# A change to a kernel

A Trainium2 kernel in Tile for eight cores. Each change is traced through the code before it is run; then its result is given, and at the end why.

## The inputs

From the reference program:

~~~python
D_MODEL = 1024
BATCH = 1
SEQ = 512
DEPTH = 2
SB_HEADS = 4
SB_HEAD_DIM = 64
Q_BLOCK = 128
RET_HEADS = 4
RET_QK_DIM = 64
RET_V_DIM = 128
RET_CHUNK = 128
ROPE_BASE = 10000.0
POOL_GROUPS = 4
POOL_GROUP_DIM = 64
POOL_WINDOWS = (2, 4, 8, 16)
N_BRANCHES = 3
D_FF = 2816
EPS = 1e-6
SB_W = SB_HEADS * SB_HEAD_DIM
RET_QK_W = RET_HEADS * RET_QK_DIM
RET_V_W = RET_HEADS * RET_V_DIM
POOL_W = POOL_GROUPS * POOL_GROUP_DIM
SPLITS = (SB_W, SB_W, SB_W, RET_QK_W, RET_QK_W, RET_V_W, RET_V_W, POOL_W, N_BRANCHES * D_MODEL)
D_IN = SB_W * 3 + RET_QK_W * 2 + RET_V_W * 2 + POOL_W + N_BRANCHES * D_MODEL
kernel_name = "hybrid_sb_retention_pool_macaron"
_drawn_inputs = setup_float32
def setup_float32(seed: int = 0) -> dict:
    key = jax.random.key(0)
    ks = jax.random.split(key, 20)
    def w(k, shape, fan_in):
        return jax.random.normal(k, shape, jnp.float32) * (fan_in ** -0.5)
    def gain(k, shape):
        return 1.0 + 0.02 * jax.random.normal(k, shape, jnp.float32)
    return {
        "x": jax.random.normal(ks[0], (BATCH, SEQ, D_MODEL), jnp.float32),
        "g_ffn1": gain(ks[1], (DEPTH, D_MODEL)),
        "w1_ffn1": w(ks[2], (DEPTH, D_MODEL, D_FF), D_MODEL),
        "w3_ffn1": w(ks[3], (DEPTH, D_MODEL, D_FF), D_MODEL),
        "w2_ffn1": w(ks[4], (DEPTH, D_FF, D_MODEL), D_FF),
        "g_mix": gain(ks[5], (DEPTH, D_MODEL)),
        "w_in": w(ks[6], (DEPTH, D_MODEL, D_IN), D_MODEL),
        "w_branch_sb": w(ks[7], (DEPTH, SB_W, D_MODEL), SB_W),
        "w_branch_ret": w(ks[8], (DEPTH, RET_V_W, D_MODEL), RET_V_W),
        "w_branch_pool": w(ks[9], (DEPTH, POOL_W, D_MODEL), POOL_W),
        "w_pool": w(ks[10], (DEPTH, POOL_GROUPS, POOL_GROUP_DIM, POOL_GROUP_DIM), POOL_GROUP_DIM),
        "pool_scale": gain(ks[11], (DEPTH, POOL_W)),
        "w_out": w(ks[12], (DEPTH, D_MODEL, D_MODEL), D_MODEL),
        "g_ffn2": gain(ks[13], (DEPTH, D_MODEL)),
        "w1_ffn2": w(ks[14], (DEPTH, D_MODEL, D_FF), D_MODEL),
        "w3_ffn2": w(ks[15], (DEPTH, D_MODEL, D_FF), D_MODEL),
        "w2_ffn2": w(ks[16], (DEPTH, D_FF, D_MODEL), D_FF),
        "g_final": gain(ks[17], (D_MODEL,)),
    }
def setup_float32(seed=0):
    import zlib
    import numpy as np
    out = dict(_drawn_inputs(seed))
    spreads = {}
    factors = {'g_ffn1': 4.123, 'pool_scale': 20.561, 'g_ffn2': 30.424, 'g_final': 23.808, 'g_mix': 3.659}
    for name, (base, spread) in spreads.items():
        noise = np.random.default_rng([zlib.crc32(name.encode()), seed]).standard_normal(out[name].shape)
        drawn = base * np.exp(spread * noise) if base else spread * noise
        out[name] = __import__('jax').numpy.asarray(drawn.astype(out[name].dtype))
    for name, factor in factors.items():
        out[name] = (out[name] * factor).astype(out[name].dtype)
    return out
def setup_inputs():
    return {k: jnp.asarray(v).astype(jnp.bfloat16) for k, v in setup_float32(0).items()}
~~~

## The kernel

This version passes the check below. Lines that stand in the diff are not repeated here, as marked.

~~~python
import numpy as np
import ml_dtypes
import concourse.bass as bass
from concourse import mybir
BF = mybir.dt.bfloat16
F32 = mybir.dt.float32
AF = mybir.ActivationFunctionType
OP = mybir.AluOpType
GROUPS = [list(range(8))]
MESH = ("core_a", "core_b", "hbm")
D = 1024
S = 512
L = 2
NC = 2
CH = S // NC
OT = CH // 8
NB = CH // 128
FF = 352
FT = [(0, 128), (128, 128), (256, 96)]
EPS = 1e-6
def input_shard_spec():
    return {
        "w1_ffn1": (None, None, MESH), "w3_ffn1": (None, None, MESH), "w2_ffn1": (None, MESH, None),
        "w1_ffn2": (None, None, MESH), "w3_ffn2": (None, None, MESH), "w2_ffn2": (None, MESH, None),
        "w_branch_sb": (None, None, MESH), "w_branch_ret": (None, None, MESH), "w_branch_pool": (None, None, MESH),
        "w_out": (None, MESH, None),
    }
def tables():
    half = 32
    inv = 10000.0 ** (-np.arange(half) / half)
    pos = np.arange(S)
    ang = pos[:, None] * inv[None, :]
    cos = np.concatenate([np.cos(ang), np.cos(ang)], 1).T
    sin = np.concatenate([np.sin(ang), np.sin(ang)], 1).T
    kt = np.zeros((4, 128, 2, S), np.float32)
    qt = np.zeros((8, 128, 2, NC, 128), np.float32)
    for h in range(4):
        lg = np.log(1.0 - 2.0 ** (-5.0 - h))
        dec = np.exp(pos * lg)
        kt[h, :64, 0] = 1.0
        kt[h, 64:, 0] = cos / dec / 8.0
        kt[h, 64:, 1] = sin / dec / 8.0
        for p in range(2):
            for c in range(NC):
                t = c * CH + p * 128 + np.arange(128)
                qt[2 * h + p, :64, 0, c] = 0.125
                qt[2 * h + p, 64:, 0, c] = cos[:, t] * dec[t]
                qt[2 * h + p, 64:, 1, c] = sin[:, t] * dec[t]
    msk = np.zeros((2, 128, 4, 128), np.float32)
    pool = np.zeros((8, 128, 5, 128), np.float32)
    kk, qq = np.arange(128)[:, None], np.arange(128)[None, :]
    for p in range(2):
        for j in range(2):
            dq = p * 128 + qq - (j * 128 + kk)
            msk[p, :, j] = np.where(dq > 0, 0.0, -1e30)
            msk[p, :, 2 + j] = np.where(dq >= 0, 1.0, 0.0)
        for g, win in enumerate((2, 4, 8, 16)):
            for i, (c, blk) in enumerate([(0, 0), (0, 1), (1, 1), (1, 2), (1, 3)]):
                t = c * CH + p * 128 + qq
                s = blk * 128 + kk
                cnt = np.minimum(t + 1, win)
                pool[2 * g + p, :, i] = np.where((s <= t) & (s > t - win), 1.0 / cnt, 0.0) - (s == t)
    swap = np.zeros((128, 128), np.float32)
    for i in range(32):
        swap[96 + i, 64 + i] = -1.0
        swap[64 + i, 96 + i] = 1.0
    sel = np.zeros((128, 16), np.float32)
    for i in range(128):
        sel[i, i % 16] = 1.0
    sel2 = np.zeros((128, NB, OT), np.float32)
    for i in range(128):
        for b in range(NB):
            sel2[i, b, b * 16 + i % 16] = 1.0
    tri = np.where(kk > qq, -1.0, 0.0)
    cb = np.concatenate([swap, tri, np.eye(128), sel, sel2.reshape(128, -1)], 1)
    return kt, qt, msk, pool, cb.astype(np.float32)
def kernel(tc, ins, outs):
    nc = tc.nc
    out = outs[0]
    b16 = ml_dtypes.bfloat16
    kt_np, qt_np, msk_np, pool_np, cb_np = tables()
    NCB = cb_np.shape[1]
    kt_d = nc.inline_tensor(kt_np.reshape(4, 128, 2 * S), name="kt_tab")
    qt_d = nc.inline_tensor(qt_np.reshape(8, 128, 2 * NC * 128), name="qt_tab")
    mp_np = np.concatenate([np.stack([msk_np[i % 2] for i in range(8)]), pool_np], 2)
    mp_d = nc.inline_tensor(mp_np.reshape(8, 128, 9 * 128).astype(b16), name="mp_tab")
    cb_d = nc.inline_tensor(cb_np.astype(b16), name="cb_tab")
    id_d = nc.inline_tensor(np.eye(128, dtype=np.float32), name="id_tab")
    from contextlib import ExitStack
    with ExitStack() as st:
        wp = st.enter_context(tc.sbuf_pool(name="wp", bufs=1))
# ... lines 92 to 98 stand in the diff
        nc.scalar.preload_act_table_set("natural_log_exp_and_others")
        xrow = wp.tile([NC * OT, D], BF, name="xrow")
        for c in range(NC):
            dma(out=xrow[c * OT:(c + 1) * OT, :], in_=ins["x"][0, bass.ds(c * CH + pid * OT, OT), :])
        cb = wp.tile([128, NCB], BF, name="cb")
        dma(out=cb[:], in_=cb_d[:, :])
        swap, tri, ident = cb[:, 0:128], cb[:, 128:256], cb[:, 256:384]
        sel = cb[:, 384:400]
        sel2 = cb[:, 400:400 + NB * OT].rearrange("p (b t) -> p b t", b=NB)
        gains = wp.tile([48, 128], BF, name="gains")
        for i, n in enumerate(("g_ffn1", "g_mix", "g_ffn2")):
            dma(out=gains[16 * i:16 * i + 16, :], in_=ins[n][:, :].rearrange("l (a b) -> (l a) b", b=128))
        ones = wp.tile([128, 128], BF, name="ones")
        nc.vector.memset(ones[:], 1.0)
        nones = wp.tile([128, 128], BF, name="nones")
        nc.vector.memset(nones[:], -1.0)
        epsb = wp.tile([128, 2], F32, name="epsb")
        nc.vector.memset(epsb[:, 0:1], EPS)
        nc.vector.memset(epsb[:, 1:2], 1.0)
# ... lines 118 to 188 stand in the diff
        xT = [wp.tile([128, 8, OT], F32, name=f"xT{c}") for c in range(NC)]
        Q = [wp.tile([128, 2, 128], BF, name=f"Q{c}") for c in range(NC)]
        for c in range(NC):
            nc.gpsimd.memset(Q[c][:], 0.0)
        kTs = [[wp.tile([128, CH], BF, name=f"kT{l}{c}") for c in range(NC)] for l in range(L)]
        vNs = [[[wp.tile([128, 256], BF, name=f"vN{l}{c}{b}") for b in range(NB)] for c in range(NC)] for l in range(L)]
        shared = [t[:] for t in hT + yT] + [t[:] for r in rcv for t in r]
        nsem = NC * (3 * L * NB + 3 * L + L + 1)
        cc = st.enter_context(tc.collective(replica_groups=GROUPS, shared_outs=shared, sems=nsem))
        sems = iter(cc.sems)
        def bcast(dst, src, **kw):
# ... lines 200 to 252 stand in the diff
        def by_block(t):
# ... lines 254 to 274 stand in the diff
            h = hT[c]
# ... lines 276 to 296 stand in the diff
            r2 = sp.tile([128, CH], F32, name="r2", bufs=1)
            nc.vector.tensor_tensor(r1[:], kp[:, 0, :], ktab[:, 0, t0], OP.mult)
            nc.vector.tensor_tensor(r2[:], kp[:, 1, :], ktab[:, 1, t0], OP.mult)
            nc.vector.tensor_tensor(kT[:], r1[:], r2[:], OP.add)
            q1 = sp.tile([128, 128], F32, name="q1", bufs=1)
            q2 = sp.tile([128, 128], F32, name="q2", bufs=1)
            nc.vector.tensor_tensor(q1[:], qg[:, 0, :], qtab[:, 0, c, :], OP.mult)
            nc.vector.tensor_tensor(q2[:], qg[:, 2, :], qtab[:, 1, c, :], OP.mult)
            nc.vector.tensor_tensor(Q[c][0:64, 0, :], q1[0:64], q2[0:64], OP.add)
            nc.vector.tensor_tensor(Q[c][64:128, 1, :], q1[64:128], q2[64:128], OP.add)
# ... lines 307 to 404 stand in the diff
            yps = []
# ... lines 406 to 414 stand in the diff
            nc.vector.tensor_tensor(sm[:], acc[:, 0:1], acc[:, 1:2], OP.add)
            nc.scalar.activation(sm[:], sm[:], AF.Ln, scale=1.0 / D, bias=eps1[:OT])
            nc.scalar.activation(sm[:], sm[:], AF.Exp, scale=-0.5)
            o = sp.tile([OT, D], BF, name="o", bufs=1)
            for n in range(2):
                sl = slice(n * 512, (n + 1) * 512)
                nc.vector.scalar_tensor_tensor(o[:, sl], yps[n][:OT, :], sm[:], gfin[:, sl], OP.mult, OP.mult)
            na = 128 // OT
            fin = hT[c][:].rearrange("p r k t -> p r (k t)")
            bcast(fin, o[:], repeat="R t (a f) -> S (a t) R f", sizes={"a": na})
# ... lines 425 to 446 stand in the diff
~~~

## The check

Each version is built for the chip and then run in the instruction-level simulator with its race detector on. The run must end, and the outputs must be finite and agree with the reference within bounds. A version can fail by a data race, a semaphore race, a deadlock, NaN or inf, wrong values, a read of memory that it has not written, or a refusal by the build. The simulator fills memory that was never written with NaN and refuses most reads of bytes that still belong to an earlier tile. Tile gives a tile its slot at its first write; tiles of one tag take their slots in the order in which the code first writes them, while other ready work may be reordered; a deadlock over slots is found when the kernel is built.

## Change 1, to the kernel above

~~~diff
--- before.py
+++ after.py
@@ -92,7 +92,8 @@
         sp = st.enter_context(tc.sbuf_pool(name="sp", bufs=2))
         ps = st.enter_context(tc.psum_pool(name="ps", bufs=1))
         pid = nc.sync.partition_id()
-        hh = nc.sync.snap(pid // 2)
+        pida = nc.scalar.partition_id()
+        ha = nc.scalar.snap(pida // 2)
         pidv = nc.vector.partition_id()
         parv = nc.vector.snap(pidv % 2)
         dma = nc.sync.dma_start
@@ -118,71 +119,70 @@
         eps1 = epsb[:, 0:1]
         one1 = epsb[:, 1:2]
         W = [dict() for _ in range(L)]
+        adma = nc.scalar.dma_start
+        def ffn_tiles(l, f):
+            W[l][f"f{f}"] = (wp.tile([128, 8, FF], BF, name=f"w1_{l}{f}"), wp.tile([128, 8, FF], BF, name=f"w3_{l}{f}"),
+                             wp.tile([128, 3, D], BF, name=f"w2_{l}{f}"))
         def load_ffn(l, f):
-            w1 = wp.tile([128, 8, FF], BF, name=f"w1_{l}{f}")
-            w3 = wp.tile([128, 8, FF], BF, name=f"w3_{l}{f}")
-            w2 = wp.tile([128, 3, D], BF, name=f"w2_{l}{f}")
-            for t, n in ((w1, "w1"), (w3, "w3")):
-                src = ins[f"{n}_ffn{f}"][l].rearrange("(k p) n -> p k n", p=128)
-                for k0 in (0, 4):
-                    dma(out=t[:, k0:k0 + 4, :], in_=src[:, k0:k0 + 4, :])
+            w1, w3, w2 = W[l][f"f{f}"]
+            for k0 in (0, 4):
+                for t, n in ((w1, "w1"), (w3, "w3")):
+                    src = ins[f"{n}_ffn{f}"][l].rearrange("(k p) n -> p k n", p=128)
+                    yield 1.2, adma(out=t[:, k0:k0 + 4, :], in_=src[:, k0:k0 + 4, :])
             src = ins[f"w2_ffn{f}"][l]
-            dma(out=w2[:, 0:2, :], in_=src[0:256, :].rearrange("(k p) n -> p k n", p=128))
-            dma(out=w2[0:96, 2, :], in_=src[256:352, :])
-            W[l][f"f{f}"] = (w1, w3, w2)
-        def load_mix(l):
-            w = ins["w_in"][l].rearrange("(k p) n -> p k n", p=128)
-            wk = wp.tile([128, 8, 128], BF, name=f"wk{l}")
-            wv = wp.tile([128, 8, 256], BF, name=f"wv{l}")
-            wq = wp.tile([128, 8, 256], BF, name=f"wq{l}")
-            wg = wp.tile([128, 3, 8, 128], BF, name=f"wg{l}")
-            dma(out=wk[:, :, 0:64], in_=w[:, :, bass.ds(256 + hh * 64, 64)])
-            dma(out=wk[:, :, 64:128], in_=w[:, :, bass.ds(1024 + hh * 64, 64)])
-            dma(out=wv[:, :, 0:64], in_=w[:, :, bass.ds(512 + hh * 64, 64)])
-            dma(out=wv[:, :, 64:128], in_=w[:, :, bass.ds(2304 + hh * 64, 64)])
-            dma(out=wv[:, :, 128:256], in_=w[:, :, bass.ds(1280 + hh * 128, 128)])
-            dma(out=wq[:, :, 0:64], in_=w[:, :, bass.ds(hh * 64, 64)])
-            dma(out=wq[:, :, 64:128], in_=w[:, :, bass.ds(768 + hh * 64, 64)])
-            dma(out=wq[:, :, 128:256], in_=w[:, :, bass.ds(1792 + hh * 128, 128)])
-            for b in range(3):
-                dma(out=wg[:, b], in_=w[:, :, bass.ds(2560 + b * D + pid * 128, 128)])
-            wb = wp.tile([128, 12, 128], BF, name=f"wb{l}")
+            for k in range(2):
+                yield 0.73, adma(out=w2[:, k, :], in_=src[k * 128:(k + 1) * 128, :])
+            yield 0.73, adma(out=w2[0:96, 2, :], in_=src[256:352, :])
+        def mix_tiles(l):
+            t = (wp.tile([128, 8, 128], BF, name=f"wk{l}"), wp.tile([128, 8, 256], BF, name=f"wv{l}"),
+                 wp.tile([128, 8, 256], BF, name=f"wq{l}"), wp.tile([128, 3, 8, 128], BF, name=f"wg{l}"),
+                 wp.tile([128, 12, 128], BF, name=f"wb{l}"), wp.tile([128, D], BF, name=f"wo{l}"),
+                 wp.tile([128, 128], BF, name=f"wpl{l}"), wp.tile([128, 1], F32, name=f"psc{l}"))
+            wb, wpl = t[4], t[6]
             nc.gpsimd.memset(wb[64:128, 0:4, :], 0.0)
             nc.gpsimd.memset(wb[0:64, 8:12, :], 0.0)
-            dma(out=wb[0:64, 0:4, :], in_=ins["w_branch_sb"][l].rearrange("(h p) n -> p h n", p=64))
-            dma(out=wb[:, 4:8, :], in_=ins["w_branch_ret"][l].rearrange("(h p) n -> p h n", p=128))
-            dma(out=wb[64:128, 8:12, :], in_=ins["w_branch_pool"][l].rearrange("(h p) n -> p h n", p=64))
-            wo = wp.tile([128, D], BF, name=f"wo{l}")
-            dma(out=wo[:], in_=ins["w_out"][l])
-            wpl = wp.tile([128, 128], BF, name=f"wpl{l}")
             nc.gpsimd.memset(wpl[:], 0.0)
-            dma(out=wpl[64:128, 64:128], in_=ins["w_pool"][l, bass.ds(hh, 1)].rearrange("o c e -> (o c) e"))
+            W[l]["mix"] = t
+        def load_mix(l):
+            wk, wv, wq, wg, wb, wo, wpl, psc = W[l]["mix"]
+            w = ins["w_in"][l].rearrange("(k p) n -> p k n", p=128)
+            yield 0.73, adma(out=wk[:, :, 0:64], in_=w[:, :, bass.ds(256 + ha * 64, 64)])
+            yield 0.73, adma(out=wk[:, :, 64:128], in_=w[:, :, bass.ds(1024 + ha * 64, 64)])
+            yield 0.73, adma(out=wq[:, :, 0:64], in_=w[:, :, bass.ds(ha * 64, 64)])
+            yield 0.73, adma(out=wq[:, :, 64:128], in_=w[:, :, bass.ds(768 + ha * 64, 64)])
+            yield 1.46, adma(out=wq[:, :, 128:256], in_=w[:, :, bass.ds(1792 + ha * 128, 128)])
+            yield 0.73, adma(out=wv[:, :, 0:64], in_=w[:, :, bass.ds(512 + ha * 64, 64)])
+            yield 0.73, adma(out=wv[:, :, 64:128], in_=w[:, :, bass.ds(2304 + ha * 64, 64)])
+            yield 1.46, adma(out=wv[:, :, 128:256], in_=w[:, :, bass.ds(1280 + ha * 128, 128)])
+            if l == 0:
+                yield 0.73, adma(out=ktab[:].rearrange("p a b -> p (a b)"), in_=kt_d[bass.ds(ha, 1)].rearrange("o p f -> (o p) f"))
+                yield 0.5, adma(out=qtab[:].rearrange("p a b c -> p (a b c)"), in_=qt_d[bass.ds(pida, 1)].rearrange("o p f -> (o p) f"))
+                yield 0.9, adma(out=mp[:].rearrange("p a b -> p (a b)"), in_=mp_d[bass.ds(pida, 1)].rearrange("o p f -> (o p) f"))
+            yield 0.1, adma(out=wpl[64:128, 64:128], in_=ins["w_pool"][l, bass.ds(ha, 1)].rearrange("o c e -> (o c) e"))
             pscb = wp.tile([128, 1], BF, name=f"pscb{l}")
-            psc = wp.tile([128, 1], F32, name=f"psc{l}")
-            dma(out=pscb[64:128, :], in_=ins["pool_scale"][l, bass.ds(hh * 64, 64)].rearrange("(p o) -> p o", o=1))
+            yield 0.1, adma(out=pscb[64:128, :], in_=ins["pool_scale"][l, bass.ds(ha * 64, 64)].rearrange("(p o) -> p o", o=1))
             nc.gpsimd.tensor_copy(psc[64:128, :], pscb[64:128, :])
-            W[l]["mix"] = (wk, wv, wq, wg, wb, wo, wpl, psc)
-        load_ffn(0, 1)
+            for b in range(3):
+                yield 1.46, adma(out=wg[:, b], in_=w[:, :, bass.ds(2560 + b * D + pida * 128, 128)])
+            yield 0.4, adma(out=wb[0:64, 0:4, :], in_=ins["w_branch_sb"][l].rearrange("(h p) n -> p h n", p=64))
+            yield 0.73, adma(out=wb[:, 4:8, :], in_=ins["w_branch_ret"][l].rearrange("(h p) n -> p h n", p=128))
+            yield 0.4, adma(out=wb[64:128, 8:12, :], in_=ins["w_branch_pool"][l].rearrange("(h p) n -> p h n", p=64))
+            yield 0.73, adma(out=wo[:], in_=ins["w_out"][l])
+        def load_last():
+            yield 0.2, adma(out=identf[:], in_=id_d[:, :])
+            yield 0.2, adma(out=gfin[:], in_=ins["g_final"][:].rearrange("(o n) -> o n", o=1).broadcast_to([OT, D]))
+        for l in range(L):
+            ffn_tiles(l, 1)
+            mix_tiles(l)
+            ffn_tiles(l, 2)
         ktab = wp.tile([128, 2, S], F32, name="ktab")
         qtab = wp.tile([128, 2, NC, 128], F32, name="qtab")
         mp = wp.tile([128, 9, 128], BF, name="mp")
-        load_mix(0)
-        dma(out=ktab[:].rearrange("p a b -> p (a b)"), in_=kt_d[bass.ds(hh, 1)].rearrange("o p f -> (o p) f"))
-        dma(out=qtab[:].rearrange("p a b c -> p (a b c)"), in_=qt_d[bass.ds(pid, 1)].rearrange("o p f -> (o p) f"))
-        dma(out=mp[:].rearrange("p a b -> p (a b)"), in_=mp_d[bass.ds(pid, 1)].rearrange("o p f -> (o p) f"))
+        identf = wp.tile([128, 128], F32, name="identf")
+        gfin = wp.tile([OT, D], BF, name="gfin")
         neg, caus, band = mp[:, 0:2, :], mp[:, 2:4, :], mp[:, 4:9, :]
-        load_ffn(0, 2)
-        load_ffn(1, 1)
-        load_mix(1)
-        load_ffn(1, 2)
-        identf = wp.tile([128, 128], F32, name="identf")
-        dma(out=identf[:], in_=id_d[:, :])
-        gfin = wp.tile([OT, D], BF, name="gfin")
-        dma(out=gfin[:], in_=ins["g_final"][:].rearrange("(o n) -> o n", o=1).broadcast_to([OT, D]))
         gp = ps.tile([128, 512], F32, name="gp", tag="sm", bufs=2)
-        nc.tensor.matmul(gp[:, 0:48], gains[:], ident[0:48, 0:48], start=True, stop=True)
         gT = wp.tile([128, 6, 8], F32, name="gT")
-        nc.vector.tensor_copy(gT[:].rearrange("p a b -> p (a b)"), gp[:, 0:48])
         hT = [wp.tile([128, 8, 8, OT], BF, name=f"hT{c}") for c in range(NC)]
         rcv = [[wp.tile([128, D], BF, name=f"rcv{c}{b}") for b in range(NB)] for c in range(NC)]
         yT = [wp.tile([128, 8, 2, 128], BF, name=f"yT{c}") for c in range(NC)]
@@ -200,53 +200,80 @@
             s = next(sems)
             inc = cc.remote_dma_broadcast_einops(dst, src, remote_sem=s, **kw)
             cc.wait_inc(s, inc, acquire=[dst])
+        clock = [0.0]
+        def mm(o, lhs, rhs, start, stop):
+            n = 1
+            for d in rhs.shape[1:]:
+                n *= d
+            clock[0] += max(0.03, n / 1950.0 + 0.003)
+            nc.tensor.matmul(o, lhs, rhs, start=start, stop=stop)
+        def run(streams):
+            live = [dict(g=g, ready=r, rank=0, i=i) for i, (g, r) in enumerate(streams)]
+            last = None
+            while live:
+                now = [s for s in live if s["ready"] <= clock[0] + 1e-9]
+                if not now:
+                    clock[0] = min(s["ready"] for s in live)
+                    continue
+                s = min(now, key=lambda s: (s["rank"], s is not last, s["i"]))
+                try:
+                    d, s["rank"] = next(s["g"])
+                    s["ready"] = clock[0] + d
+                    if s["rank"] == 1:
+                        last = s
+                except StopIteration:
+                    live.remove(s)
+        HEAVY, LIGHT, FILL = 1, 0, 2
+        done = {}
+        def until(key):
+            while key not in done:
+                yield 0.1, LIGHT
         def norm_send(c, gi):
             x = xT[c]
-            sq = sp.tile([128, 8, OT], BF, name="sq")
+            sq = sp.tile([128, 8, OT], BF, name=f"sq{c}", bufs=1)
             nc.scalar.activation(sq[:], x[:], AF.Square)
-            xg = sp.tile([128, 8, OT], F32, name="xg")
+            xg = sp.tile([128, 8, OT], F32, name=f"xg{c}", bufs=1)
             nc.vector.tensor_tensor(xg[:], x[:], gT[:, gi, :].unsqueeze(2).broadcast_to([128, 8, OT]), OP.mult)
+            yield 0.7, LIGHT
             ss = ps.tile([128, 512], F32, name="ss", tag="sm", bufs=2)
             for k in range(8):
-                nc.tensor.matmul(ss[:, 0:OT], ones[:], sq[:, k, :], start=k == 0, stop=k == 7)
+                mm(ss[:, 0:OT], ones[:], sq[:, k, :], k == 0, k == 7)
             lg = sp.tile([128, OT], F32, name="lg")
             nc.scalar.activation(lg[:], ss[:, 0:OT], AF.Ln, scale=1.0 / D, bias=eps1)
             rs = sp.tile([128, OT], F32, name="rs")
             nc.scalar.activation(rs[:], lg[:], AF.Exp, scale=-0.5)
-            hs = sp.tile([128, 8, OT], BF, name="hs")
+            hs = sp.tile([128, 8, OT], BF, name=f"hs{c}", bufs=1)
             nc.vector.tensor_tensor(hs[:], xg[:], rs[:].unsqueeze(1).broadcast_to([128, 8, OT]), OP.mult)
             bcast(hT[c][:], hs[:], repeat="R p k t -> S p R k t")
+            yield 3.2, HEAVY
         def start(c):
             xp = ps.tile([128, 512], F32, name="xp", tag="sm", bufs=2)
             xv = xp[:, 0:8 * OT].rearrange("p (k t) -> p k t", k=8)
             for k in range(8):
-                nc.tensor.matmul(xv[:, k, :], xrow[:, k * 128:(k + 1) * 128], ident[0:NC * OT, c * OT:(c + 1) * OT], start=True, stop=True)
+                mm(xv[:, k, :], xrow[:, k * 128:(k + 1) * 128], ident[0:NC * OT, c * OT:(c + 1) * OT], True, True)
             nc.vector.tensor_copy(xT[c][:], xv)
-            norm_send(c, 0)
+            yield from norm_send(c, 0)
         def reduce_norm(c, gi):
             rp = ps.tile([128, 512], F32, name="rp", tag="sm", bufs=2)
             rv = rp[:, 0:8 * OT].rearrange("p (k t) -> p k t", k=8)
             for b in range(NB):
                 for k in range(8):
-                    nc.tensor.matmul(rv[:, k, b * 16:b * 16 + 16], rcv[c][b][:, k * 128:(k + 1) * 128], sel, start=True, stop=True)
+                    mm(rv[:, k, b * 16:b * 16 + 16], rcv[c][b][:, k * 128:(k + 1) * 128], sel, True, True)
             nc.vector.tensor_tensor(xT[c][:], xT[c][:], rv, OP.add)
-            norm_send(c, gi)
-        def sigmoid(src, n, name, parts=128):
-            e = sp.tile([128, n], F32, name=name + "e", tag="sge%d" % n)
-            nc.scalar.activation(e[:parts], src, AF.Exp, scale=-1.0)
-            nc.scalar.activation(e[:parts], e[:parts], AF.Ln, bias=one1[:parts])
-            nc.scalar.activation(e[:parts], e[:parts], AF.Exp, scale=-1.0)
-            return e
+            yield from norm_send(c, gi)
+        def sigmoid(e, src):
+            nc.scalar.activation(e, src, AF.Exp, scale=-1.0)
+            nc.scalar.activation(e, e, AF.Ln, bias=one1[:e.shape[0]])
+            nc.scalar.activation(e, e, AF.Exp, scale=-1.0)
         def send_partial(c, b, lhs, w, ks):
             snd = sp.tile([128, D], BF, name="snd", bufs=2)
-            for n in range(2):
-                yp = ps.tile([128, 512], F32, name="yp", tag="mm", bufs=4)
-                for i, (lt, rt) in enumerate(zip(lhs, w)):
-                    nc.tensor.matmul(yp[:], lt, rt[:, n * 512:(n + 1) * 512], start=i == 0, stop=i == ks - 1)
-                if n == 0:
-                    nc.scalar.activation(snd[:, 0:512], yp[:], AF.Copy)
-                else:
-                    nc.vector.tensor_copy(snd[:, 512:1024], yp[:])
+            yps = [ps.tile([128, 512], F32, name="yp", tag="mm", bufs=4) for n in range(2)]
+            for part in ((range(ks - 1), [ks - 1]) if ks > 1 else ([0],)):
+                for n in range(2):
+                    for i in part:
+                        mm(yps[n][:], lhs[i], w[i][:, n * 512:(n + 1) * 512], i == 0, i == ks - 1)
+            nc.scalar.activation(snd[:, 0:512], yps[0][:], AF.Copy)
+            nc.vector.tensor_copy(snd[:, 512:1024], yps[1][:])
             bcast(rcv[c][b][:], snd[:], rearrange="R (S t) f -> S (R t) f", sizes={"t": 16})
         def own_order(t):
             return t.rearrange("p (r b t) -> p r b t", b=NB, t=16)
@@ -254,21 +281,31 @@
             return t.rearrange("p b (r t) -> p r b t", t=16)
         def ffn(l, f, c):
             w1, w3, w2 = W[l][f"f{f}"]
-            u = sp.tile([128, 3, NB, 128], BF, name="u")
+            u = sp.tile([128, 3, NB, 128], BF, name=f"u{c}", bufs=1)
+            pend = None
+            def tail(j, m, a, s, ab):
+                nc.vector.scalar_tensor_tensor(a[:m], a[:m], 0.5, s[:m], OP.mult, OP.mult)
+                nc.vector.tensor_tensor(by_block(u[:m, j]), own_order(a[:m]), own_order(ab[:m, 1, :]), OP.mult)
             for j, (o, m) in enumerate(FT):
                 ab = ps.tile([128, 2, CH], F32, name="ab", tag="mm", bufs=4)
+                a = sp.tile([128, CH], F32, name=f"a{c}")
+                s = sp.tile([128, CH], F32, name=f"s{c}")
                 for i, w in enumerate((w1, w3)):
                     for k in range(8):
-                        nc.tensor.matmul(ab[:m, i, :].rearrange("p (r t) -> p r t", t=OT), w[:, k, o:o + m], hT[c][:, :, k, :], start=k == 0, stop=k == 7)
-                a = sp.tile([128, CH], F32, name="a")
-                nc.vector.tensor_scalar(a[:m], ab[:m, 0, :], -40.0, None, OP.max)
-                s = sigmoid(a[:m], CH, "ff", m)
-                t = a
-                nc.vector.scalar_tensor_tensor(t[:m], a[:m], 0.5, s[:m], OP.mult, OP.mult)
-                nc.vector.tensor_tensor(by_block(u[:m, j]), own_order(t[:m]), own_order(ab[:m, 1, :]), OP.mult)
+                        mm(ab[:m, i, :].rearrange("p (r t) -> p r t", t=OT), w[:, k, o:o + m], hT[c][:, :, k, :], k == 0, k == 7)
+                    if i == 0:
+                        nc.vector.tensor_scalar(a[:m], ab[:m, 0, :], -40.0, None, OP.max)
+                        sigmoid(s[:m], a[:m])
+                        if pend:
+                            tail(*pend)
+                        yield 0, HEAVY
+                pend = (j, m, a, s, ab)
+                yield (0.4 if j == 2 else 0), HEAVY
+            tail(*pend)
             for b in range(NB):
                 send_partial(c, b, [u[:m, j, b, :] for j, (o, m) in enumerate(FT)],
                              [w2[:m, j, :] for j, (o, m) in enumerate(FT)], 3)
+                yield (0 if b == 0 else 2.3), (HEAVY if b == 0 else LIGHT)
         def mix_a(l, c):
             wk, wv, wq, wg, wb, wo, wpl, psc = W[l]["mix"]
             nkb = NB * (c + 1)
@@ -276,21 +313,24 @@
             hc = sp.tile([128, 8, NB, 128], BF, name="hc", bufs=1)
             for b in range(NB):
                 nc.vector.tensor_copy(hc[:, :, b, :].rearrange("p k (r t) -> p r k t", t=OT), h[:, 4 * b:4 * b + 4, :, :])
+            kp = ps.tile([128, 2, CH], F32, name="kp", tag="mm", bufs=4)
+            for k in range(8):
+                mm(kp[:, 0, :].rearrange("p (r t) -> p r t", t=OT), wk[:, k, :], h[:, :, k, :], k == 0, k == 7)
+            kraw = sp.tile([128, CH], BF, name="kraw", bufs=1)
+            nc.scalar.activation(kraw[:], kp[:, 0, :], AF.Copy)
             myh = sp.tile([128, 8, 128], BF, name="myh", bufs=1)
             nc.vector.tensor_copy(myh[:], hc[:, :, bass.ds(parv, 1), :].rearrange("p k o t -> p k (o t)"))
-            kp = ps.tile([128, 2, CH], F32, name="kp", tag="mm", bufs=4)
-            for k in range(8):
-                nc.tensor.matmul(kp[:, 0, :].rearrange("p (r t) -> p r t", t=OT), wk[:, k, :], h[:, :, k, :], start=k == 0, stop=k == 7)
-            kraw = sp.tile([128, CH], BF, name="kraw", bufs=1)
-            nc.scalar.activation(kraw[:], kp[:, 0, :], AF.Copy)
             qg = ps.tile([128, 4, 128], F32, name="qg", tag="mm", bufs=4)
             for i in range(2):
                 for k in range(8):
-                    nc.tensor.matmul(qg[:, i, :], wq[:, k, i * 128:(i + 1) * 128], myh[:, k, :], start=k == 0, stop=k == 7)
-            qraw = sp.tile([128, 128], BF, name="qraw", bufs=1)
-            nc.scalar.activation(qraw[:], qg[:, 0, :], AF.Copy)
-            nc.tensor.matmul(kp[:, 1, :], swap, kraw[:], start=True, stop=True)
-            nc.tensor.matmul(qg[:, 2, :], swap, qraw[:], start=True, stop=True)
+                    mm(qg[:, i, :], wq[:, k, i * 128:(i + 1) * 128], myh[:, k, :], k == 0, k == 7)
+                if i == 0:
+                    qraw = sp.tile([128, 128], BF, name="qraw", bufs=1)
+                    nc.scalar.activation(qraw[:], qg[:, 0, :], AF.Copy)
+            gm = sp.tile([128, 128], F32, name=f"gm{c}", bufs=1)
+            nc.vector.tensor_scalar(gm[:], qg[:, 1, :], -40.0, None, OP.max)
+            mm(kp[:, 1, :], swap, kraw[:], True, True)
+            mm(qg[:, 2, :], swap, qraw[:], True, True)
             kT = kTs[l][c]
             t0 = slice(c * CH, (c + 1) * CH)
             r1 = sp.tile([128, CH], F32, name="r1", bufs=1)
@@ -307,98 +347,103 @@
             vp = ps.tile([128, NB, 256], F32, name="vp", tag="mm", bufs=4)
             for b in range(NB):
                 for k in range(8):
-                    nc.tensor.matmul(vp[:, b, :], hc[:, k, b, :], wv[:, k, :], start=k == 0, stop=k == 7)
-                if b == 0:
-                    nc.scalar.activation(vNs[l][c][b][:], vp[:, b, :], AF.Copy)
-                else:
-                    nc.vector.tensor_copy(vNs[l][c][b][:], vp[:, b, :])
+                    mm(vp[:, b, :], hc[:, k, b, :], wv[:, k, :], k == 0, k == 7)
+                nc.scalar.activation(vNs[l][c][b][:], vp[:, b, :], AF.Copy)
+            done["kv", l, c] = 1
+            yield 0, LIGHT
+            if c:
+                yield from until(("kv", l, c - 1))
             kTa = [kTs[l][j // NB][:, (j % NB) * 128:(j % NB) * 128 + 128] for j in range(nkb)]
             vN = [vNs[l][j // NB][j % NB] for j in range(nkb)]
             zz = ps.tile([128, 4, 2, 128], F32, name="zz", tag="at", bufs=1)
             for j in range(nkb):
                 d = j - (nkb - 2)
-                nc.tensor.matmul(zz[:, j].rearrange("p a b -> p (a b)"), kTa[j], Q[c][:].rearrange("p a b -> p (a b)"), start=True, stop=d < 0)
+                mm(zz[:, j].rearrange("p a b -> p (a b)"), kTa[j], Q[c][:].rearrange("p a b -> p (a b)"), True, d < 0)
                 if d >= 0:
-                    nc.tensor.matmul(zz[:, j, 0, :], ident, neg[:, d, :], start=False, stop=True)
+                    mm(zz[:, j, 0, :], ident, neg[:, d, :], False, True)
             z = zz[:, 0:nkb, 0, :]
             e = sp.tile([128, 4, 128], F32, name="e", bufs=1)
             ev = e[:, 0:nkb, :]
             nc.scalar.activation(ev, z, AF.Abs)
             nc.scalar.activation(ev, ev, AF.Exp, scale=-1.0)
             nc.scalar.activation(ev, ev, AF.Ln, bias=one1)
+            pr = sp.tile([128, 4, 128], BF, name="pr", bufs=1)
+            if nkb > 2:
+                nc.vector.tensor_copy(pr[:, 0:nkb - 2, :], zz[:, 0:nkb - 2, 1, :])
+            nc.vector.tensor_tensor(pr[:, nkb - 2:nkb, :], zz[:, nkb - 2:nkb, 1, :], caus, OP.mult)
+            yield 0.9, LIGHT
+            yp = ps.tile([128, 4, 128], F32, name="yq", tag="sm", bufs=2)
+            for j in range(nkb):
+                mm(yp[:, 1, :], vN[j][:, 128:256], pr[:, j, :], j == 0, j == nkb - 1)
+            ys = sp.tile([128, 2, 128], BF, name="ys")
+            pb = [(0, 0), (1, 1)] if c == 0 else [(2, 1), (3, 2), (4, 3)]
+            for i, (t, j) in enumerate(pb):
+                mm(yp[:, 2, :], vN[j][:, 0:128], band[:, t, :], i == 0, i == len(pb) - 1)
             spl = sp.tile([128, 4, 128], BF, name="spl", bufs=1)
             nc.vector.scalar_tensor_tensor(spl[:, 0:nkb, :], z, 0.0, ev, OP.max, OP.add)
             lb = sp.tile([128, 4, 128], F32, name="lb", bufs=1)
             nc.vector.scalar_tensor_tensor(lb[:, 0:nkb, :], z, 0.0, ev, OP.min, OP.subtract)
-            pr = sp.tile([128, 4, 128], BF, name="pr", bufs=1)
-            if nkb > 2:
-                nc.scalar.activation(pr[:, 0:nkb - 2, :], zz[:, 0:nkb - 2, 1, :], AF.Copy)
-            nc.vector.tensor_tensor(pr[:, nkb - 2:nkb, :], zz[:, nkb - 2:nkb, 1, :], caus, OP.mult)
-            af = ps.tile([128, 4, 128], F32, name="af", tag="sm", bufs=2)
-            for j in range(nkb):
-                for i in range(j, nkb):
-                    nc.tensor.matmul(af[:, j, :], tri if i == j else nones[:], spl[:, i, :], start=i == j, stop=i == nkb - 1)
-            nc.vector.tensor_tensor(lb[:, 0:nkb, :], lb[:, 0:nkb, :], af[:, 0:nkb, :], OP.add)
-            wt = sp.tile([128, 4, 128], BF, name="wt", bufs=1)
-            nc.scalar.activation(wt[:, 0:nkb, :], lb[:, 0:nkb, :], AF.Exp)
-            yp = ps.tile([128, 4, 128], F32, name="yq", tag="sm", bufs=2)
-            for j in range(nkb):
-                nc.tensor.matmul(yp[:, 1, :], vN[j][:, 128:256], pr[:, j, :], start=j == 0, stop=j == nkb - 1)
-            ys = sp.tile([128, 2, 128], BF, name="ys")
-            pb = [(0, 0), (1, 1)] if c == 0 else [(2, 1), (3, 2), (4, 3)]
-            for i, (t, j) in enumerate(pb):
-                nc.tensor.matmul(yp[:, 2, :], vN[j][:, 0:128], band[:, t, :], start=i == 0, stop=i == len(pb) - 1)
             pd = sp.tile([128, 128], BF, name="pd", bufs=1)
             nc.vector.tensor_copy(pd[:], yp[:, 2, :])
             y2 = sp.tile([128, 128], BF, name="y2", bufs=1)
             nc.scalar.activation(y2[:], yp[:, 1, :], AF.Square)
+            sg = sp.tile([128, 128], F32, name="sg", bufs=1)
+            sigmoid(sg[:], gm[:])
+            yield 0.8, LIGHT
+            af = ps.tile([128, 4, 128], F32, name="af", tag="sm", bufs=2)
+            for j in range(nkb):
+                for i in range(j, nkb):
+                    mm(af[:, j, :], tri if i == j else nones[:], spl[:, i, :], i == j, i == nkb - 1)
+            nc.vector.tensor_tensor(lb[:, 0:nkb, :], lb[:, 0:nkb, :], af[:, 0:nkb, :], OP.add)
+            wt = sp.tile([128, 4, 128], BF, name="wt", bufs=1)
+            nc.scalar.activation(wt[:, 0:nkb, :], lb[:, 0:nkb, :], AF.Exp)
             yp2 = ps.tile([128, 4, 128], F32, name="yq2", tag="sm", bufs=2)
-            nc.tensor.matmul(yp2[:, 0, :], ones[:], y2[:], start=True, stop=True)
-            nc.tensor.matmul(yp2[:, 1, :], wpl[:], pd[:], start=True, stop=True)
-            gm = sp.tile([128, 128], F32, name="gm")
-            nc.vector.tensor_scalar(gm[:], qg[:, 1, :], -40.0, None, OP.max)
-            sg = sigmoid(gm[:], 128, "gg")
+            mm(yp2[:, 0, :], ones[:], y2[:], True, True)
+            mm(yp2[:, 1, :], wpl[:], pd[:], True, True)
             nc.vector.tensor_tensor(gm[:], gm[:], sg[:], OP.mult)
-            lr = sp.tile([128, 128], F32, name="lr")
+            lr = sp.tile([128, 128], F32, name="lr", bufs=1)
             nc.scalar.activation(lr[:], yp2[:, 0, :], AF.Ln, scale=1.0 / 128, bias=eps1)
             nc.scalar.activation(lr[:], lr[:], AF.Exp, scale=-0.5)
+            nc.scalar.activation(ys[64:128, 1, :], yp2[64:128, 1, :], AF.Copy, scale=psc[64:128, :])
             nc.vector.tensor_tensor(gm[:], gm[:], lr[:], OP.mult)
             nc.vector.tensor_tensor(ys[:, 0, :], gm[:], yp[:, 1, :], OP.mult)
+            yield 1.0, LIGHT
             for j in range(nkb):
-                nc.tensor.matmul(yp[:, 0, :], vN[j][:, 0:128], wt[:, j, :], start=j == 0, stop=j == nkb - 1)
+                mm(yp[:, 0, :], vN[j][:, 0:128], wt[:, j, :], j == 0, j == nkb - 1)
             nc.vector.tensor_copy(ys[0:64, 1, :], yp[0:64, 0, :])
-            nc.scalar.activation(ys[64:128, 1, :], yp2[64:128, 1, :], AF.Copy, scale=psc[64:128, :])
             bcast(yT[c][:], ys[:], repeat="R p a t -> S p R a t")
+            yield 2.5, HEAVY
+        gates = {}
         def mix_gates(l, c):
             wg = W[l]["mix"][3]
-            gs = []
             for b in range(3):
                 g = ps.tile([128, 2, CH], F32, name="gt", tag="mm", bufs=4)
                 for k in range(8):
-                    nc.tensor.matmul(g[:, 0, :].rearrange("p (r t) -> p r t", t=OT), wg[:, b, k, :], hT[c][:, :, k, :], start=k == 0, stop=k == 7)
-                gc = sp.tile([128, CH], F32, name=f"gs{b}")
+                    mm(g[:, 0, :].rearrange("p (r t) -> p r t", t=OT), wg[:, b, k, :], hT[c][:, :, k, :], k == 0, k == 7)
+                gc = sp.tile([128, CH], F32, name=f"gs{c}{b}", bufs=1)
                 nc.vector.tensor_scalar(gc[:], g[:, 0, :], -40.0, None, OP.max)
-                nc.scalar.activation(gc[:], gc[:], AF.Exp, scale=-1.0)
-                nc.scalar.activation(gc[:], gc[:], AF.Ln, bias=one1)
-                nc.scalar.activation(gc[:], gc[:], AF.Exp, scale=-1.0)
-                gs.append(gc)
-            return gs
-        def mix_b(l, c, gs):
+                sigmoid(gc[:], gc[:])
+                gates[l, c, b] = gc
+                yield 0, FILL
+        def mix_b(l, c):
             wk, wv, wq, wg, wb, wo, wpl, psc = W[l]["mix"]
             m = []
             for b in range(3):
                 bp = ps.tile([128, 2, CH], F32, name="bp", tag="mm", bufs=4)
                 for h in range(4):
                     rhs = yT[c][:, 2 * h:2 * h + 2, 0 if b == 1 else 1, :]
-                    nc.tensor.matmul(bp[:, 0, :].rearrange("p (r t) -> p r t", r=2), wb[:, 4 * b + h, :], rhs, start=h == 0, stop=h == 3)
-                t = gs[b]
-                nc.vector.tensor_tensor(t[:], gs[b][:], bp[:, 0, :], OP.mult)
+                    mm(bp[:, 0, :].rearrange("p (r t) -> p r t", r=2), wb[:, 4 * b + h, :], rhs, h == 0, h == 3)
+                t = gates[l, c, b]
+                nc.vector.tensor_tensor(t[:], t[:], bp[:, 0, :], OP.mult)
                 m.append(t)
-            nc.vector.tensor_tensor(m[0][:], m[0][:], m[1][:], OP.add)
-            mg = sp.tile([128, NB, 128], BF, name="mg")
+                if b == 1:
+                    nc.vector.tensor_tensor(m[0][:], m[0][:], m[1][:], OP.add)
+            mg = sp.tile([128, NB, 128], BF, name="mg", bufs=1)
             nc.vector.tensor_tensor(by_block(mg[:]), own_order(m[0][:]), own_order(m[2][:]), OP.add)
+            yield 0.6, HEAVY
             for b in range(NB):
                 send_partial(c, b, [mg[:, b, :]], [wo[:]], 1)
+            yield 2.3, LIGHT
         def finish(c):
             acc = sp.tile([OT, 2], F32, name="acc")
             junk = sp.tile([OT, 512], BF, name="junk", bufs=1)
@@ -406,9 +451,9 @@
             for n in range(2):
                 yp = ps.tile([128, 512], F32, name="fy", tag="mm", bufs=4)
                 for b in range(NB):
-                    nc.tensor.matmul(yp[:OT, :], sel2[:, b, :], rcv[c][b][:, n * 512:(n + 1) * 512], start=b == 0, stop=False)
+                    mm(yp[:OT, :], sel2[:, b, :], rcv[c][b][:, n * 512:(n + 1) * 512], b == 0, False)
                 for k in range(4):
-                    nc.tensor.matmul(yp[:OT, k * 128:(k + 1) * 128], xT[c][:, 4 * n + k, :], identf[:], start=False, stop=k == 3)
+                    mm(yp[:OT, k * 128:(k + 1) * 128], xT[c][:, 4 * n + k, :], identf[:], False, k == 3)
                 nc.scalar.activation(junk[:], yp[:OT, :], AF.Square, accum_out=acc[:, n:n + 1])
                 yps.append(yp)
             sm = sp.tile([OT, 1], F32, name="sm1")
@@ -425,22 +470,53 @@
             dst = out[0, c * CH:(c + 1) * CH, :].rearrange("(r t) (a f) -> a t r f", t=OT, a=na)
             for a in range(na):
                 dma(out=dst[a], in_=fin[a * OT:(a + 1) * OT])
-        for c in range(NC):
-            start(c)
-        for l in range(L):
-            for c in range(NC):
-                ffn(l, 1, c)
-                reduce_norm(c, 2 + l)
-            gs = {}
-            for c in range(NC):
-                mix_a(l, c)
-                gs[c] = mix_gates(l, c)
-            for c in range(NC):
-                mix_b(l, c, gs[c])
-                reduce_norm(c, 4 + l)
-            for c in range(NC):
-                ffn(l, 2, c)
+        def chunk(c):
+            for l in range(L):
+                yield from ffn(l, 1, c)
+                yield from reduce_norm(c, 2 + l)
+                fill = mix_gates(l, c)
+                run_later.append(fill)
+                yield from mix_a(l, c)
+                for _ in fill:
+                    yield 0, HEAVY
+                yield from mix_b(l, c)
+                yield from reduce_norm(c, 4 + l)
+                yield from ffn(l, 2, c)
                 if l + 1 < L:
-                    reduce_norm(c, l + 1)
+                    yield from reduce_norm(c, l + 1)
                 else:
                     finish(c)
+        run_later = []
+        def filler():
+            while len(over) < NC:
+                for f in list(run_later):
+                    r = next(f, None)
+                    if r is None:
+                        run_later.remove(f)
+                        continue
+                    yield r
+                    break
+                else:
+                    yield 0.3, FILL
+        over = []
+        def whole(c):
+            yield from chunk(c)
+            over.append(c)
+        def loader():
+            for d, _ in load_ffn(0, 1):
+                pass
+            yield 8.0, LIGHT
+            for g, pace in ((load_mix(0), 1.2), (load_ffn(0, 2), 1.8), (load_ffn(1, 1), 2.2), (load_mix(1), 2.2), (load_ffn(1, 2), 2.2), (load_last(), 2.0)):
+                for d, _ in g:
+                    yield d * pace, LIGHT
+        E = mybir.EngineType
+        with tc.manual_schedule(engines={E.PE, E.Activation, E.DVE, E.Pool}):
+            ld = loader()
+            next(ld)
+            nc.tensor.matmul(gp[:, 0:48], gains[:], ident[0:48, 0:48], start=True, stop=True)
+            nc.vector.tensor_copy(gT[:].rearrange("p a b -> p (a b)"), gp[:, 0:48])
+            for c in range(NC):
+                for _ in start(c):
+                    pass
+            clock[0] = 0.0
+            run([(whole(0), 0.0), (whole(1), 2.0), (filler(), 0.0), (ld, 0.0)])
~~~

### Trace

1. Hunks in order.
- Head: `hh` on sync becomes `pida`/`ha` on scalar.
- Loads: they become generators on `nc.scalar.dma_start`. Weight tiles are created first, and `identf` and `gfin` move up.
- Helpers: `mm` adds time to `clock[0]`; `run` interleaves generators; `until` waits on `done`. `norm_send` gets per-chunk `sq`, `xg`, `hs`.
- `ffn`: per-chunk `u`, `a`, `s`, with a deferred `tail`. PSUM tag "mm", 4 slots.
- `mix_a`: split by yields. `zz` is on tag "at" with `bufs=1`; `yq`, `af`, `yq2` are on "sm" with 2 slots; `e`, `pr`, `spl`, `lb`, `wt`, `pd`, `y2`, `sg`, `lr` have `bufs=1`, shared by the chunks.
- `mix_gates` and `mix_b`: gates per chunk, `mg` with `bufs=1`.
- Driver: `chunk`, `filler`, `loader`, all inside `tc.manual_schedule(engines={E.PE, E.Activation, E.DVE, E.Pool})`.

2. Head and DMA queue. `ha` is a scalar-engine value and every `bass.ds(ha ...)` is inside an `adma`, so register and queue match. `pid` stays for `xrow`. The Trainium skill (DMA page) treats a plain copy from ACT as HWDGE, with no cast needed here: `ktab` is F32 from an F32 table and `mp` is bf16 from bf16. Legal.

3. PSUM space. "mm" holds 4 banks, "sm" 2, and `zz` is 4*2*128*4 = 4096 bytes per partition, so 2 banks. The total is 8 of 8, which fits.

4. Cost numbers for `mm`. A 256-column product costs 256/1950+0.003 = 0.1343, so eight cost 1.074. One 512-column product costs 0.2656, so a `send_partial` with ks=3 (six products) costs 1.593. Products of 16 or 32 columns cost 0.03.

5. `run`, first trips. At 0 `whole(0)` runs j=0, i=0 to 1.074 and becomes HEAVY with `last` = whole 0. Filler and loader, still rank 0, run once each. `whole(0)` runs i=1 to 2.148. `whole(1)` is ready at 2.0 with its initial rank 0, so it precedes the HEAVY `whole(0)`. It runs to 3.223 and becomes `last`.

6. Middle trips. The key `(s["rank"], s is not last, s["i"])` prefers the last HEAVY stream, so chunk 1 keeps the PE for its five remaining halves, to 8.594. It then yields 0.4. Chunk 0 runs its four remaining halves to 12.89. Chunk 1 sends both blocks, to 16.08, and sleeps 2.3 until 18.38. Chunk 0 sends both, to 19.27, and sleeps until 21.57. Chunk 1 is now ahead.

7. "mm" in `ffn`. At each yield one `ab` per chunk is live, because `tail(*pend)` precedes the yield after i=0. The peak is 2+1, or 2+1 in `send_partial`. In `mix_a`, `kp`, `qg` and `vp` are all consumed before the first yield, so 3+1 at most. Four slots suffice.

8. Are weights traced before their readers? Loader steps fall on segment ends: `wk` at 1.07, the second `wk` half near 3.22, `wq` parts near 4.30, 5.37 and 6.45, `wv` parts near 8.59, 9.67 and 10.74, `ktab` near 12.89, `qtab` 14.49, `mp` 16.08, `wpl` 17.67, `pscb` 19.27, `wg` from about 19.75 to 23.3. The first `mix_a` starts near 23.9 (step 9). They come first, and `load_ffn(0, 1)` is traced whole by `next(ld)`. No unwritten read appears in this stretch.

9. Reaching `mix_a`. Chunk 1 runs `reduce_norm` to 19.75, yields 0.7, runs `ss` to about 20.69, then `yield 3.2, HEAVY` makes it ready near 23.9. Chunk 0 does the same from 21.57: 22.05, 22.75, 22.99, ready near 26.2, and it is now `last`. At 23.9 chunk 1 enters `mix_a(0, 1)`: `kp` 1.07, `qg` 1.10, swaps 0.20, `vp` 2.15, so about 4.5, to 28.4. It sets `done["kv", 0, 1]` and yields.

10. The wait for chunk 0. Chunk 1 resumes into `yield from until(("kv", l, c - 1))`. The key is absent, so it yields `0.1, LIGHT` and is ready at 28.5. Chunk 0, ready since 26.2, runs its first part to about 32.9. The shared `hc`, `kraw`, `myh`, `r1` and so on were last read by chunk 1 before its yield, so these slots pass. It sets `done["kv", 0, 0]`, then yields 0, LIGHT.

11. Next choice at 32.9: both chunks have rank 0, and chunk 0 is `last`, so it goes first. It writes `zz` (slot "at" 0), `e` and `pr`, and stops at `yield 0.9, LIGHT`, ready near 34.2. Still untraced for this `zz` are the `spl` and `lb` operations, which read `z`. The clock is about 33.3.

12. Who runs at 33.3? Chunk 1 has been ready since 28.5 with rank 0 and its key is now in `done`. Nothing else keeps it back. It goes through `zz = ps.tile([128, 4, 2, 128], F32, name="zz", tag="at", bufs=1)` and traces its `zz` matmuls while chunk 0's `zz` is live. Can this resolve? A slot is released after all accessors of the earlier tile, including chunk 0's `spl` and `lb` on DVE.

13. DVE order. Chunk 1 traces `nc.vector.tensor_copy(pr[:, 0:nkb - 2, :], zz[:, 0:nkb - 2, 1, :])` (nkb=4) and the `caus` product in this same segment, before its 0.9 yield. Chunk 0's `spl` is traced afterwards, at 34.2 or later. With PE, Activation and DVE held to the written order by `manual_schedule`, the cycle is: PE's chunk 1 `zz` write waits for DVE's chunk 0 `spl`/`lb`; these stand behind DVE's chunk 1 `pr`; that waits for PE's chunk 1 `zz`.

14. Does a second resource agree? `pr` and `e` also have one slot. Chunk 1's `pr` write needs chunk 0's `pr` freed, whose reader is `mm(yp[:, 1, :], vN[j][:, 128:256], pr[:, j, :], ...)` on PE, traced after chunk 1's `zz` matmuls. `e` likewise waits for chunk 0's `spl`, while ACT has chunk 1's Abs in order. Each closes a cycle of its own. If both chunks passed, two live `yq` would fill "sm" before `af`. Nothing in `until` guards these tiles; it guards only K and V.

15. Sensitivity. Would a different order of chunks at 32.9 help? With chunk 1 first, chunk 0 becomes the second writer of `zz` while chunk 1's `spl` is pending, the same cycle. The gap between the two is zero microseconds because chunk 1 waits exactly on chunk 0's mark, so small errors in the sums do not matter.

16. Weighing. Queue legality, PSUM total, "mm" slots and load order close. The slot cycle on `zz`, `pr` and `e` in the first layer follows from the traced order itself and holds on every run. The one assumption is that `manual_schedule` keeps written order on the listed engines, as its name and engine list say. Forecast: the build reports a deadlock over tile slots.

Verdict before the run: it deadlocks (chance of passing: 9 in 100).

### Result

The version deadlocked.

~~~text
concourse.bass_interp.DeadlockException: Deadlock detected!
Tile zz_719 (needed by I-720, InstMatmult from kernel.py::209) is waiting for a slot of tag 'at' of pool 'ps' (bufs=1); all of that tag's slots are held by zz_708.
If the tiles on a line above must be live at the same time, raise bufs= for their tag or give some of them another tag.
Core 0, ins I-721, InstMatmult from kernel.py::209 deadlocked waiting for instruction I-720, InstMatmult from kernel.py::209 to start in instruction I-721
Core 0, ins I-722, InstMatmult from kernel.py::209 deadlocked waiting for instruction I-720, InstMatmult from kernel.py::209 to start in instruction I-722
Core 0, ins I-724, InstMatmult from kernel.py::209 deadlocked waiting for instruction I-721, InstMatmult from kernels/tile_own_5
~~~

## Trying a fix

Steps 12 and 13 found it: zz_719 is the second chunk's zz, I-720 its first matmul, and zz_708 the first chunk's, holding the one slot of tag 'at' until the spl and lb lines traced later. The repair must exclude a chunk from attention until the other finishes, across layers too.

~~~diff
--- before.py
+++ after.py
@@ -350,8 +350,7 @@
                     mm(vp[:, b, :], hc[:, k, b, :], wv[:, k, :], k == 0, k == 7)
                 nc.scalar.activation(vNs[l][c][b][:], vp[:, b, :], AF.Copy)
-            done["kv", l, c] = 1
             yield 0, LIGHT
-            if c:
-                yield from until(("kv", l, c - 1))
+            if c or l:
+                yield from until(("at", l, c - 1) if c else ("at", l - 1, NC - 1))
             kTa = [kTs[l][j // NB][:, (j % NB) * 128:(j % NB) * 128 + 128] for j in range(nkb)]
             vN = [vNs[l][j // NB][j % NB] for j in range(nkb)]
@@ -413,4 +412,5 @@
             nc.vector.tensor_copy(ys[0:64, 1, :], yp[0:64, 0, :])
             bcast(yT[c][:], ys[:], repeat="R p a t -> S p R a t")
+            done["at", l, c] = 1
             yield 2.5, HEAVY
         gates = {}
~~~

One chunk at a time now traces from zz to its last yq read, so zz, e, pr, spl, lb, wt and sg have all readers traced before reuse, and "sm" holds one long-lived tile. The waits alternate layer by layer without a cycle, and no space is added. The main risk is tracing order: the loader must still trace layer 1's weights before their readers. A recount puts wg and wo several units ahead, so a pass is likely. Chance of passing: 77 in 100.

The patched version passed the check.

The run confirms that the patch cures the fault for the check; the patched version was not run on a chip. It adds more order than needed: "must exclude a chunk from attention until the other finishes" is false. A mark after `lb` would let chunk 1's `zz`, `e` and `pr` overlap chunk 0's later parts, if `yq` still waited. That overlap is given up. The wait across layers was not tested alone.

## Why change 1 failed

A slot is free only once every reader of its old tile has run, and the engines listed in `manual_schedule` keep the written order. The message shows the first rule at work: the one slot is still held by the first chunk's tile. The second comes from the code; the passing run agrees with it but does not test the DVE half alone. Before the change `mix_a` was traced whole, one chunk after the other, so no other chunk's write stood between a `zz` and its readers.

On a chip. The build stops while the instructions are being ordered, so no program exists and nothing reaches a chip.

The trace in hindsight. The forecast was right. Steps 11 to 13 decided it.

The case supposed in step 15 does not arise: "With chunk 1 first, chunk 0 becomes the second writer of `zz`". Chunk 1 has c=1 and cannot pass `until(("kv", l, c - 1))` before chunk 0 sets the key; afterwards chunk 0 has rank 0 and is `last`, so it wins the key in `run`. As a supposition the sentence holds: that order would close the same cycle. The finding does not depend on this.

Two times in step 8 are early. At 19.26 chunk 1 has the loader's rank and a lower index, so it goes first; `pscb` is traced near 19.74 and `wg` from about 19.87 to 23.80. All still precede the first `mix_a`.

Steps 12 and 13 assumed written order on the listed engines; the message agrees with it. Step 14 is false where it says of `pr` and `e` "Each closes a cycle of its own", and step 16 repeats it. If `zz` had a second slot, chunk 1's `zz` matmuls, chunk 0's `yq` matmuls, chunk 1's `pr` writes, chunk 0's `spl` and `lb`, and then chunk 1's Abs could run in turn; these two tags only wait behind the cycle on `zz`. In the patched version chunk 1 writes both after their old readers, since the "at" mark follows chunk 0's whole attention part.

To carry over. When a kernel is split into interleaved generators under a fixed engine order, check for each shared tag that, when its slots are all taken, no reader needed to free one is written on its engine behind work that itself waits for the tile that needs the slot. Writing every old reader first is enough, but not always necessary, as `pr` and `e` show. A mark set on K and V guards only those.
